# A change to a kernel

A Trainium2 kernel in raw Bass. Each change is traced through the code before it is run; then its result is given, and at the end why.

## The inputs

From the reference program:

~~~python
D_MODEL = 1024
BATCH = 1
SEQ = 256
DEPTH = 2
N_MEM = 256
EPS = 1e-6
A_WIDTH = D_MODEL // 2
A_CONV = 3
B_HEADS = 8
B_HEAD_DIM = D_MODEL // (2 * B_HEADS)
DILATED_PATTERN = ((128, 1), (512, 4), (2048, 16))
C_HEADS = 8
C_HEAD_DIM = D_MODEL // C_HEADS
C_CONV = 4
C_CHUNK = 64
X_HEADS = 4
X_HEAD_DIM = 64
D_FF = 2816
N_EXPERTS = 8
TOP_K = 2
D_FF_EXPERT = D_FF // 2
N_EVEN = (DEPTH + 1) // 2
N_ODD = DEPTH // 2
N_META = 16
BLOCK = 128
D_INNER = 2 * D_MODEL
SSD_HEAD_DIM = 64
SSD_HEADS = D_INNER // SSD_HEAD_DIM
SSD_GROUPS = 8
SSD_HEADS_PER_GROUP = SSD_HEADS // SSD_GROUPS
SSD_STATE = 128
CONV_WIDTH = 4
CONV_DIM = D_INNER + 2 * SSD_GROUPS * SSD_STATE
ATTN_HEAD_DIM = 64
ATTN_Q_HEADS = D_MODEL // ATTN_HEAD_DIM
ATTN_KV_HEADS = ATTN_Q_HEADS // 4
ATTN_REP = ATTN_Q_HEADS // ATTN_KV_HEADS
D_ATTN = ATTN_Q_HEADS * ATTN_HEAD_DIM
D_KV = ATTN_KV_HEADS * ATTN_HEAD_DIM
WINDOW = 128
ROPE_THETA = 10000.0
N_BRANCH = 2
D_FF_2 = 4 * D_MODEL
def setup_inputs(seed=0):
    out = dict(first_inputs(seed))
    for name, value in second_inputs(seed + 1).items():
        if name != "x":
            out[name + "_2"] = value
    return out
def setup_inputs(seed=0):
    import zlib
    import numpy as np
    out = dict(_drawn_inputs(seed))
    spreads = {}
    factors = {'norm_xattn': 8.0,
     'ev_k_norm': 2.894,
     'xa_q_norm': 2.935,
     'norm1_g_2': 3.955,
     'b_gate_2': 8.0,
     'conv_b_2': 8.0,
     'd_skip_2': 64.0,
     'ssd_norm_g_2': 5.996,
     'q_norm_g_2': 8.0,
     'k_norm_g_2': 8.0,
     'sinks_2': 26.243,
     'norm2_g_2': 2.953}
    for name, (base, spread) in spreads.items():
        noise = np.random.default_rng([zlib.crc32(name.encode()), seed]).standard_normal(out[name].shape)
        drawn = base * np.exp(spread * noise) if base else spread * noise
        out[name] = jnp.asarray(drawn.astype(out[name].dtype))
    for name, factor in factors.items():
        out[name] = (out[name] * factor).astype(out[name].dtype)
    return out
~~~

## The kernel

This version passes the check below. Parts that the changes do not touch are left out, as marked.

~~~python
from contextlib import ExitStack
import numpy as np
import concourse.bass as bass
from concourse import mybir
F32 = mybir.dt.float32
F32R = mybir.dt.float32r
U32 = mybir.dt.uint32
ALU = mybir.AluOpType
ACT = mybir.ActivationFunctionType
AX_X = mybir.AxisListType.X
P = 128
D = 1024
KD = D // P
SEQ = 256
EPS = 1e-6
NEG = -1e30
B_HEADS, B_DIM = 8, 64
# ... lines 18 to 32 left out
ATTN_HEADS, KV_HEADS, ATTN_DIM = 16, 4, 64
# ... lines 34 to 57 left out
        self.name, self.iters, self.slots, self.units, self.unit0 = name, iters, slots, units, unit0
# ... lines 59 to 70 left out
def plan_stream():
# ... lines 72 to 114 left out
    for seg in order:
        looped = seg.iters > 1
        assert not looped or len(seg.slots) % RING == 0
        seg.unit_base, seg.part_base, seg.slot_base = units_before, parts_before, slots_before
        n, nu, npart = len(seg.slots), len(seg.units), seg.parts
        seg.ring = [(position + j) % RING for j in range(n)]
# ... lines 121 to 126 left out
        seg.dram_base = slots_before - reread
# ... lines 128 to 131 left out
        seg.full0, seg.full_step, seg.ring_free0, seg.split_free0 = [], [], [], []
        for j, s in enumerate(seg.ring):
# ... lines 134 to 137 left out
            half = [i for i in range(n) if seg.buf[i] == seg.buf[j]]
# ... lines 139 to 157 left out
    for seg, after in zip(order, order[1:] + [None]):
        seg.after = after
        seg.split_cols = list(seg.slots)
# ... lines 161 to 175 left out
    a.after, b.after = b, seg.after
# ... lines 177 to 192 left out
    at, out = 0, {}
# ... lines 194 to 199 left out
        self.sem, self.base = sem, 0
    def at(self, n):
        return self.base + n
    def close(self, n):
        self.base += n
class Steps:
    def __init__(self, sem):
        self.sem, self.count = sem, 0
    def mark(self, ins):
        self.count += 1
        ins.then_inc(self.sem, 1)
        return self.count
# ... lines 212 to 226 left out
        self.split = self.sem("slot_split")
# ... lines 228 to 237 left out
        self.dve_steps = Steps(self.sem("dve_step"))
# ... lines 239 to 244 left out
        first = nc.lookup_mloc(self.router).addr + 4 * KD * N_EXPERTS
# ... lines 246 to 250 left out
        self.arena = sb("arena", [P, self.arena_cols])
# ... lines 252 to 269 left out
        self.ps = ctx.enter_context(nc.psum_tensor("ps", [P, 8, 512], F32))
    def sem(self, name):
        return self.ctx.enter_context(self.nc.semaphore(name))
    def counted(self, name):
        if name not in self.counts:
            self.counts[name] = Counted(self.sem(name))
        return self.counts[name]
    def par(self, name, first=0, n=1):
        at = self.par_at[name][0] + first
# ... lines 279 to 281 left out
    def con(self, name, first=0, n=None, rows=P):
        at, size = self.con_at[name]
        return self.consts[0:rows, at + first:at + first + (size if n is None else n)]
# ... lines 285 to 288 left out
    def area(self, at, *dims):
        n = int(np.prod(dims))
        assert at + n <= self.arena_cols, (at, n)
        v = self.arena[:, at:at + n]
        if len(dims) == 2:
            v = v.rearrange("p (a b) -> p a b", b=dims[1])
        elif len(dims) == 3:
            v = v.rearrange("p (a b c) -> p a b c", b=dims[1], c=dims[2])
        return v, at + n
# ... lines 298 to 333 left out
    high, low = (half[seg.buf[j]][:, 0:cols] for half in p.split_of(seg))
# ... lines 335 to 345 left out
def gemm(p, name, xs, T, act_unit=None, dve_unit=None, signals=(), pair=lambda j: j % 2, before=None,
         act_late=None, dve_late=None, beside=None, first=0, lead=None, lead_parts=None):
    for seg in p.plan[name]:
        nu = len(seg.units)
        @p.block.tensor
        def _(pe):
            def body(i):
                for j, unit in enumerate(seg.units):
# ... lines 354 to 363 left out
                    for s in used:
# ... lines 365 to 368 left out
                        for w, parts in ((p.wh, (0, 1)), (p.wl, (0,))):
                            if w is p.wl and s in seg.first_used[j]:
                                pe.wait_ge(p.split, number)
# ... lines 372 to 422 left out
def keep_clock(p, pe, n, bank=6):
# ... lines 424 to 449 left out
def norm(p, src, gain, gain0, T):
# ... lines 451 to 453 left out
    sums, means, roots, normed, high, low = (p.counted(s) for s in ("sums_ready", "means_ready", "roots_ready", "normed", "high_ready", "low_ready"))
# ... lines 455 to 465 left out
    def _(dve):
# ... lines 467 to 474 left out
        for c, ks in enumerate(pairs):
            dve.wait_ge(high.sem, high.at(c + 1))
            dve.tensor_tensor(x_low[:, ks], p.u[:, ks, 0:T], x_high[:, ks].bitcast(F32), ALU.subtract).then_inc(low.sem, 1)
# ... lines 478 to 480 left out
def unit_lead(p, pe, seg, bank, x, T, middle):
# ... lines 482 to 484 left out
    high, low = p.counted("high_ready"), p.counted("low_ready")
# ... lines 486 to 492 left out
    pe.wait_ge(p.split, seg.slot_base + s + 1)
    for c, chunk in enumerate(unit):
        for slot, k, col, xk, which in chunk:
# ... lines 496 to 503 left out
def unit_parts(p, pe, seg, bank, x, T, ready, done):
# ... lines 505 to 516 left out
    pe.wait_ge(p.split, seg.slot_base + s + 1)
    for c, chunk in enumerate(unit):
        for slot, k, col, xk, which in chunk:
            mm = pe.matmul(p.ps[:, bank + c, 0:T], p.wl[b][:, col:col + P], x[0][:, xk, 0:T], start=False, stop=(k == KD - 1))
    mm.then_inc(p.part_done, 1)
def to_tokens(p, src, n_chunks, tiles, dst):
    groups = [(i, o, n, c, min(4, n_chunks - c)) for i, (o, n) in enumerate(tiles) for c in range(0, n_chunks, 4)]
    turned, moved = p.counted("turned"), p.counted("moved")
    @p.block.tensor
    def _(pe):
        for g, (i, o, n, c0, m) in enumerate(groups):
            if g >= 4:
                pe.wait_ge(moved.sem, moved.at(g - 3))
# ... lines 530 to 533 left out
    def _(act):
        for g, (i, o, n, c0, m) in enumerate(groups):
            act.wait_ge(turned.sem, turned.at(g + 1))
            act.activation(dst[0:n, i, c0 * P:(c0 + m) * P], p.ps[0:n, 4 + g % 4, 0:m * P], ACT.Copy).then_inc(moved.sem, 1)
# ... lines 538 to 540 left out
def opening(p, x_tok, mem_tok, meta_tok, mem_x, memory, work):
    T = SEQ
    x_high, x_low = p.halves(T)
    sq = p.u[:, :, 0:T]
    turned, moved, squares, sums, means, roots, normed, high = (p.counted(s) for s in (
# ... lines 546 to 548 left out
    def _(pe):
        def turn(g, src, i, c0, n):
            if g >= 4:
                pe.wait_ge(moved.sem, moved.at(g - 3))
# ... lines 553 to 571 left out
    def _(act):
        def move(g, dst, c0, o, n):
            act.wait_ge(turned.sem, turned.at(g + 1))
            bank = p.ps[:, 4 + g % 4, :].rearrange("p (c t) -> p c t", t=P)
            act.activation(dst[:, c0:c0 + 4, o:o + n], bank[:, :, 0:n], ACT.Copy).then_inc(moved.sem, 1)
# ... lines 577 to 590 left out
    def _(dve):
        for g, (i, c0) in enumerate(groups):
            dve.wait_ge(moved.sem, moved.at(g + 1))
# ... lines 594 to 612 left out
    q, k, v, v_mem, v_tok, gains, q_scale, fill, conv, cat, at = work
    opening_products(p, mem_x, memory, q, k, v, v_mem, v_tok, at)
    opening_attention(p, q, k, v_mem, v_tok, gains, q_scale, fill, conv, cat, mem_x[0], at)
def opening_products(p, mem_x, memory, q, k, v, v_mem, v_tok, at):
    T = SEQ
    seg = p.plan["open"][0]
    N = len(seg.units)
    mem_sq, at = p.area(at, KD, T)
    mem_n, at = p.area(at, 2, 2, T)
    sq = p.work[:, 0:8 * T].rearrange("p (b k t) -> p b k t", b=4, k=2)
    rstd = p.rstd[:, 0:T]
    squares, sums, means, roots, normed, high, low = (p.counted(s) for s in (
        "squares_ready", "sums_ready", "means_ready", "roots_ready", "normed", "high_ready", "low_ready"))
    v_turned, v_taken = p.counted("v_turned"), p.counted("v_taken")
# ... lines 627 to 671 left out
    def _(act):
# ... lines 673 to 682 left out
        def high_part(i):
            ks = slice(2 * (i % 4), 2 * (i % 4) + 2)
            act.wait_ge(normed.sem, normed.at(i + 1))
            act.activation(mem_x[i // 4][0][:, ks], mem_n[:, i % 2], ACT.Copy).then_inc(high.sem, 1)
        for j in range(N):
            round_slot(p, act, *next_slot(seg, j, 0))
            if j == 0:
                for c in range(4):
                    ks = slice(2 * c, 2 * c + 2)
# ... lines 692 to 698 left out
            if j == 8:
                act.wait_ge(v_turned.sem, v_turned.at(1))
                for i in range(2):
                    act.activation(v_tok[:, i], p.ps[:, FREE + 2 * i, :], ACT.Copy).then_inc(v_taken.sem, 1)
            evict(j)
    @p.block.vector
    def _(dve):
# ... lines 706 to 710 left out
        def low_part(i):
            ks = slice(2 * (i % 4), 2 * (i % 4) + 2)
            dve.wait_ge(high.sem, high.at(i + 1))
            dve.tensor_tensor(mem_x[i // 4][1][:, ks], mem_n[:, i % 2], mem_x[i // 4][0][:, ks].bitcast(F32), ALU.subtract).then_inc(low.sem, 1)
        for j in range(N):
# ... lines 716 to 719 left out
            if j == 1:
                dve.wait_ge(roots.sem, roots.at(1))
                p.dve_steps.link(dve, dve.reciprocal(rstd, rstd))
            if 1 <= j <= 4:
# ... lines 724 to 727 left out
                for i in (2 * j - 2, 2 * j - 1):
                    low_part(i)
    for c, n in ((squares, 4), (sums, 1), (means, 1), (roots, 1), (normed, 8), (high, 8), (low, 8)):
        c.close(n)
def turn_memory(p, pe, v_mem, layer, bank):
    for i in range(2):
        for c in range(2):
            mm = pe.transpose(p.ps[:, bank, i * 256 + c * P:i * 256 + (c + 1) * P], v_mem[:, 2 * layer + c, i * P:(i + 1) * P], p.con("ident"))
    return mm
# ... lines 737 to 769 stand in the diff
        p.pool_steps.link(pool, pool.memset(padded[:, :, 0:A_CONV - 1], 0.0))
        pool.tensor_tensor(padded[:, :, A_CONV - 1:], gc, xc, ALU.mult).then_inc(gated.sem, 1)
    @p.block.tensor
    def _(pe):
        x = p.halves(T)
        def quarter(j, part):
            c = (part // 2,)
            if part % 2 == 0:
                unit_high(p, pe, seg, j, j % 2, x, T, cs=c, apart=False)
# ... lines 779 to 802 stand in the diff
        for c in range(2):
            mm = pe.matmul(p.ps[0:16, 5, 0:T], p.head_cols(2, 6 + c, 16), sq[:, 1, c], start=False, stop=(c == 1))
        mm.then_inc(sums.sem, 1)
        quarter(0, 1)
# ... lines 807 to 813 left out
        pe.wait_ge(v_taken.sem, v_taken.at(4))
        for c in range(8):
            mm = pe.matmul(p.ps[:, 4 + c // 2, c % 2 * T:(c % 2 + 1) * T], picks[:, c * P:(c + 1) * P], rows, start=True, stop=True)
            if c % 2:
# ... lines 818 to 841 stand in the diff
                    quarter(w // 4, w % 4)
        pe.wait_ge(moved.sem, moved.at(N))
        unit_high(p, pe, after, 0, SCORE, split, T, part=slice(6, 8))
        unit_low(p, pe, after, 0, SCORE, split, T)
        for j in range(1, 4):
            unit_high(p, pe, after, j, 0 if j % 2 else SCORE, split, T)
            unit_low(p, pe, after, j, 0 if j % 2 else SCORE, split, T)
    def start_of(j):
        w = 4 * j - PRE * 4 - 2
        return 0 if w <= 0 else w * N // (U * 4 - PRE * 4 - 2)
# ... lines 852 to 871 stand in the diff
        def cat_high_part(u):
            act.wait_ge(product.sem, product.at(u + 1))
            act.activation(split[0][:, 2 * u:2 * u + 2], cat[:, 2 * u:2 * u + 2], ACT.Copy).then_inc(cat_high.sem, 1)
        act.wait_ge(v_turned.sem, v_turned.at(2))
# ... lines 876 to 878 left out
        act.activation(rows, rows, ACT.Sqrt)
        act.activation(q_scale, q_scale, ACT.Sqrt).then_inc(roots.sem, 1)
        act.wait_ge(v_turned.sem, v_turned.at(3))
        act.activation(p.mem_v[:, 2:4], p.ps[:, 6, :].rearrange("p (i d) -> p i d", d=256), ACT.Copy).then_inc(v_taken.sem, 1)
# ... lines 883 to 901 stand in the diff
        for j in range(4):
            round_slot(p, act, *next_slot(after, j, 0))
            residual_high(p, act, after, j, "norm_xattn", 0)
    @p.block.vector
# ... lines 906 to 914 stand in the diff
        def taps(c):
            if c == 0:
                dve.wait_ge(gated.sem, gated.at(1))
            w = lambda t: p.par("ev_conv", t * 4 + c)
            p.dve_steps.link(dve, dve.tensor_scalar(cat[:, c], padded[:, c, 0:T], w(0), None, ALU.mult))
            for t in range(1, A_CONV):
                at = mark(dve.scalar_tensor_tensor(cat[:, c], padded[:, c, t:t + T], w(t), cat[:, c], ALU.mult, ALU.add))
                if t + 1 < A_CONV:
                    dve.wait_ge(sem, at)
        def gate_cat(u):
# ... lines 925 to 927 left out
            dve.wait_ge(sem, p.dve_steps.count)
# ... lines 929 to 932 left out
        def cat_low_part(u):
            v = slice(2 * u, 2 * u + 2)
            dve.wait_ge(cat_high.sem, cat_high.at(u + 1))
            dve.tensor_tensor(split[1][:, v], cat[:, v], split[0][:, v].bitcast(F32), ALU.subtract).then_inc(cat_low.sem, 1)
        dve.tensor_copy(picks.rearrange("r (c m) -> r c m", m=64), p.con("ident", n=16, rows=16)[:, :, None].to_broadcast([16, 16, 64]))
# ... lines 938 to 941 left out
        dve.tensor_scalar(q_scale, p.ps[:, 7, 0:16], B_DIM * EPS, None, ALU.add).then_inc(means.sem, 1)
        rest_slot(p, dve, *next_slot(seg, 0, 0))
        dve.wait_ge(roots.sem, roots.at(1))
        dve.reciprocal(q_scale, q_scale)
        dve.reciprocal(rows, rows).then_inc(inverse.sem, 1)
        rest_slot(p, dve, *next_slot(seg, 1, 0))
        dve.wait_ge(ready.sem, ready.at(1))
        for c in range(4):
            ins = scale_keys(k[:, c], gains[:, 0:1], c)
# ... lines 951 to 997 stand in the diff
        for j in range(4):
            rest_slot(p, dve, *next_slot(after, j, 0))
            dve.wait_ge(p.part_done, after.part_base + j + 1)
            b = 0 if j % 2 else SCORE
# ... lines 1002 to 1008 stand in the diff
        s.close(n)
    residual_close(p)
def residual_high(p, act, seg, j, gain, g0, src=None):
    src = p.h1 if src is None else src
    T = src.shape[-1]
    high, squares = p.counted("residual_high"), p.counted("residual_squares")
    act.wait_ge(p.unit_free, seg.unit_base + j + 1)
    for c in (2 * j, 2 * j + 1):
        ins = act.activation(p.halves(T)[0][:, c], src[:, c, 0:T], ACT.Copy, scale=p.par(gain, g0 + c))
    ins.then_inc(high.sem, 1)
    act.activation(p.u[:, 2 * j:2 * j + 2, 0:T], src[:, 2 * j:2 * j + 2, 0:T], ACT.Square).then_inc(squares.sem, 1)
def residual_low(p, dve, j, gain, g0, src=None):
    src = p.h1 if src is None else src
    T = src.shape[-1]
    high, low = p.counted("residual_high"), p.counted("residual_low")
    dve.wait_ge(high.sem, high.at(j + 1))
    x_high, x_low = p.halves(T)
    for c in (2 * j, 2 * j + 1):
        ins = dve.scalar_tensor_tensor(x_low[:, c], src[:, c, 0:T], p.par(gain, g0 + c), x_high[:, c].bitcast(F32), ALU.mult, ALU.subtract)
# ... lines 1028 to 1031 left out
def cross_attention(p, layer, late=None):
    T, X = SEQ, X_HEADS
    q_seg, o_seg = p.plan[f"xa_q{layer}"][0], p.plan[f"xa_o{layer}"][0]
    at = p.a0 + 12032
    q, at = p.area(at, 2, T)
    q_sq, at = p.area(at, 2, T)
    probs, at = p.area(at, X, 2, T)
    turned_p, at = p.area(at, X, 2, T)
    out, at = p.split_area(at, 2, T)
    small, at = p.area(at, 5, X, 2)
    q_scale, at = p.area(at, 2, X)
    spare, at = p.area(at, 4)
    peak, bias, den, inv = (small[:, i] for i in range(4))
    keys, values = p.mem_k[:, 2 * layer:2 * layer + 2], p.mem_v[:, 2 * layer:2 * layer + 2]
    low, squares = p.counted("residual_low"), p.counted("residual_squares")
    q_ok, sums, means, roots, scores, bias_ok, exp_ok, prob_ok, turn_ok, copy_ok, head_ok, high, out_low = (p.counted(s) for s in (
        "queries_ready", "sums_ready", "means_ready", "roots_ready", "scores_ready", "bias_ready", "exp_ready", "probs_ready", "probs_turned",
        "turned_ready", "heads_ready", "high_ready", "low_ready"))
# ... lines 1050 to 1053 left out
    def _(pe):
# ... lines 1055 to 1061 left out
        for part in range(3):
            pe.wait_ge(low.sem, low.at(part - 3))
            unit_high(p, pe, q_seg, 0, Q, x, T, part=slice(2 * part, 2 * part + 2))
            if part:
                row_squares(part - 1)
        unit_low(p, pe, q_seg, 0, Q, x, T, part=slice(0, 6))
        row_squares(2)
        pe.wait_ge(low.sem, low.at(0))
        unit_high(p, pe, q_seg, 0, Q, x, T, part=slice(6, 8))
        unit_low(p, pe, q_seg, 0, Q, x, T, part=slice(6, 8))
        row_squares(3).then_inc(rows_ok.sem, 1)
        def do_scores(i):
            for t in range(2):
                for h in (2 * i, 2 * i + 1):
                    lo = 64 * (h % 2)
                    mm = pe.matmul(p.ps[:, h, t * T:(t + 1) * T], q[lo:lo + 64, i, t * P:(t + 1) * P], keys[lo:lo + 64, i], start=True, stop=True)
            mm.then_inc(scores.sem, 1)
# ... lines 1079 to 1089 left out
        def do_turn(h):
            pe.wait_ge(prob_ok.sem, prob_ok.at(h + 1))
            for n in range(2):
                for t in range(2):
                    mm = pe.transpose(p.ps[:, 4 + h, n * T + t * P:n * T + (t + 1) * P], probs[:, h, t, n * P:(n + 1) * P], p.con("ident"))
            mm.then_inc(turn_ok.sem, 1)
        def do_heads(i):
            pe.wait_ge(copy_ok.sem, copy_ok.at(2 * i + 2))
            for n in range(2):
                for h in (2 * i, 2 * i + 1):
                    lo = 64 * (h % 2)
                    mm = pe.matmul(p.ps[lo:lo + 64, i, 0:T], values[:, n, 64 * h:64 * h + 64], turned_p[:, h, n], start=(n == 0), stop=(n == 1))
            mm.then_inc(head_ok.sem, 1)
# ... lines 1103 to 1112 left out
        pe.wait_ge(p.split, o_seg.slot_base + 1)
# ... lines 1114 to 1125 left out
    def _(act):
        round_slot(p, act, *next_slot(q_seg, 0, 0))
        act.wait_ge(p.part_done, q_seg.part_base + 1)
        bank = p.ps[:, Q:Q + 2, 0:T]
# ... lines 1130 to 1135 left out
        for h in range(X):
            act.wait_ge(bias_ok.sem, bias_ok.at(h + 1))
            for t in range(2):
                ins = act.activation(probs[:, h, t], p.ps[:, h, t * T:(t + 1) * T], ACT.Exp, bias=bias[:, h, t:t + 1], scale=q_scale[:, t, h:h + 1],
                                     accum_out=den[:, h, t:t + 1])
            ins.then_inc(exp_ok.sem, 1)
        for h in range(X):
            act.wait_ge(turn_ok.sem, turn_ok.at(h + 1))
            act.activation(turned_p[:, h], p.ps[:, 4 + h, :].rearrange("p (n t) -> p n t", t=T), ACT.Copy).then_inc(copy_ok.sem, 1)
        for i in range(2):
            act.wait_ge(head_ok.sem, head_ok.at(i + 1))
# ... lines 1147 to 1153 left out
    def _(dve):
        link = p.dve_steps.link
        def do_peak(h):
            dve.wait_ge(scores.sem, scores.at(h // 2 + 1))
            link(dve, dve.tensor_reduce(peak[:, h], p.ps[:, h, :].rearrange("p (t k) -> p t k", k=T), AX_X, ALU.max))
        def do_bias(h):
            dve.scalar_tensor_tensor(bias[:, h], peak[:, h], -1.0, q_scale[:, :, h], ALU.mult, ALU.mult).then_inc(bias_ok.sem, 1)
        def do_probs(h):
            dve.wait_ge(exp_ok.sem, exp_ok.at(h + 1))
            link(dve, dve.reciprocal(inv[:, h], den[:, h]))
            dve.tensor_tensor(probs[:, h], probs[:, h], inv[:, h][:, :, None].to_broadcast([P, 2, T]), ALU.mult).then_inc(prob_ok.sem, 1)
# ... lines 1165 to 1183 left out
        for i in range(2):
            dve.wait_ge(high.sem, high.at(i + 1))
            dve.tensor_tensor(out[1][:, i], p.ps[:, i, 0:T], out[0][:, i].bitcast(F32), ALU.subtract).then_inc(out_low.sem, 1)
# ... lines 1187 to 1203 left out
        mm = pe.matmul(p.ps[:, ROWS_BANK, 0:SEQ], p.con("ones"), p.u[:, c, 0:SEQ], start=(c == 0), stop=(c == KD - 1))
    mm.then_inc(sums.sem, 1)
def row_roots(p):
# ... lines 1207 to 1213 left out
    def _(dve):
# ... lines 1215 to 1217 left out
        dve.reciprocal(r, r).then_inc(inverse.sem, 1)
# ... lines 1219 to 1222 left out
def gated_hidden(p, gate, silu, prod, unit_base, chunk):
    r = p.rstd[:, 0:SEQ]
    scaled, gated, product, high, low = (p.counted(s) for s in ("gate_scaled", "gate_ready", "product_ready", "high_ready", "low_ready"))
# ... lines 1226 to 1237 left out
    def dve_late(dve, u, j):
        dve.wait_ge(high.sem, u + high.at(1))
        dve.tensor_tensor(chunk(1, u, j), prod[:, j % 2], chunk(0, u, j).bitcast(F32), ALU.subtract).then_inc(low.sem, 1)
# ... lines 1241 to 1248 left out
    T, kt = SEQ, D_FF // P
    hidden, at = p.split_area(p.a0, kt, T)
    silu, at = p.area(at, 2, T)
    prod, at = p.area(at, 2, T)
    gate, at = p.area(at, 2, T)
    first = p.plan["ff_gu"][0]
# ... lines 1255 to 1265 left out
    padded, at = p.area(at, 4, T + 3)
    acc, at = p.area(at, 4, T)
# ... lines 1268 to 1296 left out
def layer_odd(p):
    T, H, M, n = SEQ, C_HEADS, 2 * C_HEADS, DELTA_CHUNK
# ... lines 1299 to 1301 left out
    raw, at = p.area(p.a0, 24, T)
    gB, at = p.area(at, H, 2, n)
    DT, at = p.area(at, M, n)
    NT, at = p.area(at, M, n)
    attn, at = p.area(at, M, n)
# ... lines 1307 to 1310 left out
    small, _ = p.area(at_c, 7, H, 2)
# ... lines 1312 to 1325 left out
    v_tok = p.work[:, 0:M * n].rearrange("p (m t) -> p m t", t=n)
# ... lines 1327 to 1330 left out
    S, _ = p.area(at_s, H, n)
# ... lines 1332 to 1340 left out
    seg, after = p.plan["od_in"][0], p.plan["od_out"][0]
    U = len(seg.units)
# ... lines 1343 to 1349 left out
    exp_ok, R_ok, col_ok, rho_ok, c_ok, kk_ok, nt_ok, kq_ok, attn_ok = (p.counted(s) for s in (
# ... lines 1351 to 1355 left out
    turned, taken, y_raw, y_in, corner, full_ok = (p.counted(s) for s in (
# ... lines 1357 to 1360 left out
    sums, means, roots, inverse, spread, y_ok, high, low = (p.counted(s) for s in (
        "sums_ready", "means_ready", "roots_ready", "inverse_ready", "spread_ready", "heads_scaled", "high_ready", "low_ready"))
    block = lambda b: slice(64 * b, 64 * b + 64)
    group = lambda g: slice(G * g, G * g + G)
    half = lambda a: slice(8 * a, 8 * a + 8)
# ... lines 1366 to 1372 left out
    def _(pool):
# ... lines 1374 to 1376 left out
        pool.dma_start(gB.rearrange("p h c t -> p (h c) t"), p.gc_rows[None].to_broadcast([P, M, n])).then_inc(gB_in.sem, 16)
        pool.wait_ge(gB_in.sem, gB_in.at(16))
        for g in range(4):
# ... lines 1380 to 1382 left out
            pool.tensor_tensor(d, d, p.con("below")[:, None, :].to_broadcast([P, G, n]), ALU.add).then_inc(dt_ok.sem, 1)
# ... lines 1384 to 1428 left out
                pe.transpose(p.ps[0:M, 6, 0:n], flat(gc), p.con("ident")).then_inc(gc_turned.sem, 1)
# ... lines 1430 to 1669 left out
    def _(dve):
        link, mark, sem = p.dve_steps.link, p.dve_steps.mark, p.dve_steps.sem
# ... lines 1672 to 1862 left out
    h_tok, at = p.split_area(third, 2, D)
    xg, at = p.split_area(at, KD, SEQ)
    hidden, at = p.split_area(at, D_FFE // P, P)
# ... lines 1866 to 1871 left out
TOKEN_GROUPS = ((0, 0, 0, 4), (0, 1, 0, 5), (1, 0, 0, 2), (1, 1, 0, 3), (0, 0, 4, 6), (0, 1, 4, 7), (1, 0, 4, 4), (1, 1, 4, 5))
def token_copies(p, act, u):
    h_tok = expert_areas(p)[0]
    turned, moved = p.counted("turned"), p.counted("moved")
    for g in ((), (), (0, 1), (2, 3, 4, 5, 6, 7))[u]:
        half, t, c0, bank = TOKEN_GROUPS[g]
        act.wait_ge(turned.sem, turned.at(g + 1))
        act.activation(h_tok[half][:, t, c0 * P:(c0 + 4) * P], p.ps[:, bank, :], ACT.Copy).then_inc(moved.sem, 1)
def moe(p):
    T, E, N = SEQ, N_EXPERTS, EXPERT_TILES
    seg, before = p.plan["moe"][0], p.plan["xa_o1"][0]
# ... lines 1883 to 1886 left out
    hid, at = p.area(0, 3, 256)
    silu, at = p.area(at, 2, 256)
    ohT = p.arena_r[:, at:at + 2 * T].rearrange("p (e t) -> p e t", t=T)
    assert at + 2 * T <= 2048
    x, at = p.area(2048, 2, E)
    top, at = p.area(at, 2, E)
    idx, at = p.area(at, 2, 2)
    chosen, at = p.area(at, 4, E)
    mask, at = p.area(at, 2, E)
    place, at = p.area(at, 2, N)
    rw, at = p.area(at, 2, 1 + N)
    rws, at = p.area(at, 4, 1 + N)
    gap, at = p.area(at, 2, 1)
    w, at = p.area(at, 2, 2)
    shares, at = p.area(at, 4, E)
    over, at = p.area(at, 3, E)
    sel, at = p.area(at, OVERFLOW, E)
    prod, at = p.area(at, 2 * OVERFLOW, E)
    ids, at = p.area(at, OVERFLOW)
    spare, at = p.area(at, 4)
    assert at <= p.third
    by_choice = lambda v: v.rearrange("p (t c) e -> p t c e", c=2)
    logits, masked, counted, totals_in, tokens, sums, means, roots, gaps, exps, weighed, placed = (p.counted(s) for s in (
        "logits_ready", "choice_ready", "ranks_ready", "totals_taken", "turned", "sums_ready", "means_ready", "roots_ready", "logit_gaps_ready",
        "router_exp_ready", "weights_ready", "slots_ready"))
    moved, gathered, x_high, x_low, rows_raw, rows_ok = (p.counted(s) for s in (
        "moved", "tokens_gathered", "gathered_high", "gathered_low", "slot_rows_ready", "slot_rows_taken"))
    gated, turned, high, low = (p.counted(s) for s in ("gate_ready", "hidden_turned", "high_ready", "low_ready"))
# ... lines 1915 to 1935 left out
    def _(pe):
# ... lines 1937 to 1939 left out
        def turn_tokens(g):
            half, t, c0, bank = TOKEN_GROUPS[g]
# ... lines 1942 to 2012 left out
        def scatter(q, s, bank):
            tiles = pair_tiles(q)
# ... lines 2015 to 2035 left out
        def gate_up(t, j):
# ... lines 2037 to 2040 left out
            hi, lo = (v[:, :, t % 2 * P:t % 2 * P + P] for v in xg[t // 2 % 2])
# ... lines 2042 to 2337 left out
def layer_two(p, l):
    T = L2
    skip = N_META if l == 1 else 0
    S = T - skip
    xs, at = p.area(p.a0, 32, T)
    rows, at = p.area(at, 2, T)
# ... lines 2344 to 2347 left out
    H = SSD_HEADS
# ... lines 2349 to 2371 left out
    middle.after = earlier
# ... lines 2373 to 2379 left out
    M, W, A_META, COLS = N_META, SSD_R * SSD_P, 5, 6
    xdt0, at = p.area(at_q + 2216, W)
    xdec0, at = p.area(at, W)
    b_tok0, at = p.area(at, P)
    mt0, at = p.area(at, SSD_R, M)
# ... lines 2385 to 2403 left out
        ins = dve.tensor_tensor(heads(xdec0[0:M]), src, wide(ddec0[0:M, hs]), ALU.mult)
# ... lines 2405 to 2446 left out
    q, at = p.area(p.a0 + 48 * T, 8, T)
    kv, at = p.area(at, 4, T)
    gates, at = p.area(at, 16, S)
    y_split, _ = p.split_area(p.a0 + 16 * T, 16, S)
    v_tok = p.work[:, 0:768].rearrange("p (n d) -> p n d", d=256)
    k_turned = p.work[:, 768:768 + 2 * T].rearrange("p (k t) -> p k t", t=T)
    q_scale, _ = p.area(p.arena_cols - 48, 3, ATTN_HEADS)
# ... lines 2454 to 2456 left out
    split, _ = p.split_area(p.a0 + 16 * T, 8, S)
# ... lines 2458 to 2460 left out
def unit_high(p, pe, seg, j, bank, x, T, first=0, part=slice(None), cs=(0, 1), apart=True):
# ... lines 2462 to 2470 left out
        for slot, k, col, xk, which in unit[c][part]:
            for i in range(2):
                pe.matmul(unit_out(p, bank, c, T, apart), p.wh[b][:, col:col + P], x[i][:, xk, first:first + T], start=(k == 0 and i == 0), stop=False)
def unit_low(p, pe, seg, j, bank, x, T, first=0, part=slice(None), cs=(0, 1), apart=True):
# ... lines 2475 to 2485 left out
def mix(p, l, x, xs, rows, q, kv, gates, y_split, v_tok, k_turned, q_scale, skip, at, spare, early):
    T, S = L2, L2 - skip
    H, R, G, W = SSD_HEADS, SSD_R, SSD_GROUPS, SSD_R * SSD_P
    seg = p.plan[f"mix{l}"][0]
    N, M = len(seg.units), N_META
# ... lines 2491 to 2523 left out
    taken, meta_taken = p.counted("operands_taken"), p.counted("meta_operands_taken")
# ... lines 2525 to 2527 left out
    k_out, k_back, k_ok = p.counted("key_rows_out"), p.counted("key_rows_loaded"), p.counted("keys_ready")
# ... lines 2529 to 2538 left out
    def _(pool):
# ... lines 2540 to 2581 left out
        for j in range(LAST + 1):
# ... lines 2583 to 2594 left out
            if j == 16:
                pool.wait_ge(k_out.sem, k_out.at(16))
                for h in range(KV_HEADS):
                    lo = 64 * (h % 2)
# ... lines 2599 to 2603 left out
    def _(pe):
# ... lines 2605 to 2609 left out
        def meta_products(g):
            if not skip:
                for r in range(R):
                    lo = 64 * (r % 2)
                    pe.matmul(p.ps[lo:lo + 64, Y, W + r // 2 * M:W + r // 2 * M + M], xdt0[0:M, r * 64:(r + 1) * 64], mt0[0:M, r], start=True, stop=True)
            return pe.matmul(p.ps[:, ST, W:2 * W], b_tok0[0:M], xdec0[0:M], start=True, stop=True)
        def products(g, c):
            b = c
            state = s1 if c else s0
            for r in range(R):
                lo = 64 * (r % 2)
# ... lines 2621 to 2789 left out
    def _(dve):
        mark, sem = p.dve_steps.mark, p.dve_steps.sem
# ... lines 2792 to 2832 left out
        def low_part(g):
            cs = slice(2 * g, 2 * g + 2)
            dve.wait_ge(high.sem, high.at(g + 1))
            dve.tensor_tensor(y_split[1][:, cs], y[:, cs], y_split[0][:, cs].bitcast(F32), ALU.subtract).then_inc(lowered.sem, 1)
# ... lines 2837 to 2899 left out
def attention_down(p, l, q, kv, k_turned, v_tok, q_scale, skip, x, gates, S, at):
    HEADS = 2
    steps = [(hp, i) for hp in range(ATTN_HEADS // HEADS) for i, (first, _) in enumerate(CHUNKS2) if first >= skip]
    probs, at = p.area(at, 4, HEADS * (L2 + 1))
    probs = probs.rearrange("p b (h k) -> p b h k", h=HEADS)
    turned_p, at = p.area(at, 2, HEADS * 3 * P)
    turned_p = turned_p.rearrange("p b (h n t) -> p b h n t", h=HEADS, n=3)
    small, at = p.area(at, 4, 4, HEADS)
    assert at <= p.a0 + 16 * L2
    names = ("scores_ready", "scores_taken", "bias_ready", "exp_ready", "probs_ready", "probs_turned", "turned_ready", "heads_ready", "high_ready", "heads_moved")
    scores, taken, bias_ok, exp_ok, prob_ok, turn_ok, tcopy_ok, head_ok, high, moved = (p.counted(n) for n in names)
    seg = p.plan[f"ssd_down{l}"][0]
    N, U = len(steps), len(seg.units)
    SCORE, TURN, HEAD = 6, 4, 2
    lowered, scaled = p.counted("y_low_ready"), p.counted("heads_scaled")
    after = p.plan[f"attn_down{l}"][0]
    half = len(seg.units[0][0]) // 2
    def tiles(k):
        return CHUNKS2[:steps[k][1] + 1]
# ... lines 2919 to 2932 left out
    begins = [place[4 * j] for j in range(U)]
# ... lines 2934 to 2936 left out
    def _(pe):
        def do_scores(k):
            hp, i = steps[k]
# ... lines 2940 to 2949 left out
        def do_turn(k):
            nq, nk = sizes(k)
            pe.wait_ge(prob_ok.sem, prob_ok.at(k + 1))
            if k:
                pe.wait_ge(tcopy_ok.sem, tcopy_ok.at(k))
            for n, (o, rows) in enumerate(tiles(k)):
                for h in range(HEADS):
                    mm = pe.transpose(p.ps[0:rows, TURN + h, n * P:n * P + nq], probs[0:nq, k % 4, h, o:o + rows], p.con("ident", n=nq, rows=nq))
            mm.then_inc(turn_ok.sem, 1)
        def do_heads(k):
            hp = steps[k][0]
            nq, nk = sizes(k)
            g = hp // 2
            pe.wait_ge(tcopy_ok.sem, tcopy_ok.at(k + 1))
            if k >= 2:
                pe.wait_ge(moved.sem, moved.at(k - 1))
            last = len(tiles(k)) - 1
            for n, (o, rows) in enumerate(tiles(k)):
                for h in range(HEADS):
                    mm = pe.matmul(p.ps[64 * h:64 * h + 64, HEAD + k % 2, 0:nq], v_tok[0:rows, n, 64 * g:64 * g + 64], turned_p[0:rows, k % 2, h, n, 0:nq],
                                   start=(n == 0), stop=(n == last))
            mm.then_inc(head_ok.sem, 1)
# ... lines 2972 to 3006 left out
        def low_part(k):
            high_out, low_out = outputs(k)
            dve.wait_ge(high.sem, high.at(k + 1))
            dve.tensor_tensor(low_out, p.ps[:, HEAD + k % 2, 0:sizes(k)[0]], high_out.bitcast(F32), ALU.subtract).then_inc(moved.sem, 1)
# ... lines 3011 to 3058 left out
        def do_copy(k):
            nq, nk = sizes(k)
            act.wait_ge(turn_ok.sem, turn_ok.at(k + 1))
            if k >= 2:
                act.wait_ge(head_ok.sem, head_ok.at(k - 1))
            banks = p.ps[:, TURN:TURN + HEADS, 0:3 * P].rearrange("p h (n t) -> p h n t", t=P)
            full = len(tiles(k)) - 1
            ins = act.activation(turned_p[0:N_META, k % 2, :, 0, 0:nq], banks[0:N_META, :, 0, 0:nq], ACT.Copy)
            if full:
                ins = act.activation(turned_p[:, k % 2, :, 1:1 + full, 0:nq], banks[:, :, 1:1 + full, 0:nq], ACT.Copy)
            ins.then_inc(tcopy_ok.sem, 1)
        def do_out(k):
            hp, i = steps[k]
            first, nq = CHUNKS2[i]
            act.wait_ge(head_ok.sem, head_ok.at(k + 1))
            act.activation(p.halves(S)[0][:, hp, first - skip:first - skip + nq], p.ps[:, HEAD + k % 2, 0:nq], ACT.Copy).then_inc(high.sem, 1)
# ... lines 3075 to 3441 left out
~~~

## The check

Each version is built for the chip and then run in the instruction-level simulator with its race detector on. The run must end, and the outputs must be finite and agree with the reference within bounds. A version can fail by a data race, a semaphore race, a deadlock, NaN or inf, wrong values, a read of memory that it has not written, or a refusal by the build. The simulator fills memory that was never written with NaN and refuses most reads of bytes that still belong to an earlier tile.

## Change 1, to the kernel above

~~~diff
--- before.py
+++ after.py
@@ -737,33 +737,31 @@
 def opening_attention(p, q, k, v_mem, v_tok, gains, q_scale, fill, conv, cat, split, at):
     T = SEQ
     seg, opened, after = p.plan["fill"][0], p.plan["open"][0], p.plan["ev_out"][0]
-    probs, at = p.area(at, 4, T)
-    turned_p, at = p.area(at, 3, 2, P)
-    small, at = p.area(at, 4, 8)
-    masked, at = p.area(at, 3, T)
+    HEADS = 2
+    steps = [(hp, t) for hp in range(B_HEADS // HEADS) for t in range(2)]
+    probs, at = p.area(at, 4, HEADS, T)
+    turned_p, at = p.area(at, 3, HEADS * 2 * P)
+    turned_p = turned_p.rearrange("p b (h n t) -> p b h n t", h=HEADS, n=2)
+    small, at = p.area(at, 4, 4, HEADS)
     rows, at = p.area(at, T)
     rows = rows[0:16]
-    picks, at = p.area(at, 16 * 64)
-    picks = picks[0:16]
+    picks = turned_p.rearrange("p b h n t -> p (b h n t)")[0:16, 0:16 * 64]
     sq = p.work[:, 0:8 * T].rearrange("p (b k t) -> p b k t", b=4, k=2)
-    N, U = 16, len(seg.units)
+    N, U = len(steps), len(seg.units)
     SCORE, TURN, HEAD = 4, 2, 6
-    names = ("scores_ready", "masked_ready", "exp_ready", "probs_ready", "probs_turned", "turned_ready", "heads_ready", "heads_moved")
-    scores, mask_ok, exp_ok, prob_ok, turn_ok, tcopy_ok, head_ok, moved = (p.counted(n) for n in names)
+    names = ("scores_ready", "scores_taken", "bias_ready", "exp_ready", "probs_ready", "probs_turned", "turned_ready", "heads_ready", "heads_moved")
+    scores, taken, bias_ok, exp_ok, prob_ok, turn_ok, tcopy_ok, head_ok, moved = (p.counted(n) for n in names)
     high, v_turned, v_taken = p.counted("high_ready"), p.counted("v_turned"), p.counted("v_taken")
     sums, means, roots, inverse, spread, k_ok = (p.counted(s) for s in (
         "sums_ready", "means_ready", "roots_ready", "inverse_ready", "spread_ready", "keys_ready"))
     gated, product, cat_high, cat_low, ready = (p.counted(s) for s in ("conv_product_ready", "gated_product_ready", "cat_high", "cat_low", "gains_ready"))
     PRE = 2
-    begins = [4 * (j - PRE) for j in range(PRE, U)]
     gc, xc, padded = fill[:, 0:4], fill[:, 4:8], conv
-    def item(i):
-        h, t = i // 2, i % 2
-        lo = 64 * (h % 2)
-        return h, t, lo, slice(t * P, (t + 1) * P)
+    def tiles(i):
+        return steps[i][1] + 1
     def outs(i):
-        h, t, lo, tok = item(i)
-        return [o[lo:lo + 64, 4 + h // 2, tok] for o in split]
+        hp, t = steps[i]
+        return [o[:, 4 + hp, t * P:(t + 1) * P] for o in (split[0], split[1])]
     @p.block.gpsimd
     def _(pool):
         pool.wait_ge(p.unit_free, seg.unit_base + 4)
@@ -779,24 +777,32 @@
             else:
                 unit_low(p, pe, seg, j, j % 2, x, T, cs=c, apart=False)
         def do_scores(i):
-            h, t, lo, tok = item(i)
-            if i >= 2:
-                pe.wait_ge(mask_ok.sem, mask_ok.at(i - 1))
-            pe.matmul(p.ps[:, SCORE + i % 2, 0:T], q[lo:lo + 64, h // 2, tok], k[lo:lo + 64, h // 2], start=True, stop=True).then_inc(scores.sem, 1)
+            hp, t = steps[i]
+            if i:
+                pe.wait_ge(taken.sem, taken.at(i))
+            for h in range(HEADS):
+                half = slice(64 * h, 64 * h + 64)
+                mm = pe.matmul(p.ps[:, SCORE + h, 0:tiles(i) * P], q[half, hp, t * P:(t + 1) * P], k[half, hp, 0:tiles(i) * P], start=True, stop=True)
+            mm.then_inc(scores.sem, 1)
         def do_turn(i):
             pe.wait_ge(prob_ok.sem, prob_ok.at(i + 1))
             if i >= 2:
                 pe.wait_ge(tcopy_ok.sem, tcopy_ok.at(i - 1))
-            for n in range(2):
-                mm = pe.transpose(p.ps[:, TURN + i % 2, n * P:(n + 1) * P], probs[:, i % 4, n * P:(n + 1) * P], p.con("ident"))
+            for h in range(HEADS):
+                for n in range(tiles(i)):
+                    at = (2 * h + n) * P
+                    mm = pe.transpose(p.ps[:, TURN + i % 2, at:at + P], probs[:, i % 4, h, n * P:(n + 1) * P], p.con("ident"))
             mm.then_inc(turn_ok.sem, 1)
         def do_heads(i):
-            h, t, lo, tok = item(i)
+            hp, t = steps[i]
             pe.wait_ge(tcopy_ok.sem, tcopy_ok.at(i + 1))
             if i >= 2:
                 pe.wait_ge(moved.sem, moved.at(i - 1))
-            for n in range(2):
-                mm = pe.matmul(p.ps[lo:lo + 64, HEAD + i % 2, 0:P], v_tok[:, n, 64 * h:64 * h + 64], turned_p[:, i % 3, n], start=(n == 0), stop=(n == 1))
+            for n in range(tiles(i)):
+                for h in range(HEADS):
+                    at = 64 * (HEADS * hp + h)
+                    mm = pe.matmul(p.ps[64 * h:64 * h + 64, HEAD + i % 2, 0:P], v_tok[:, n, at:at + 64], turned_p[:, i % 3, h, n],
+                                   start=(n == 0), stop=(n == tiles(i) - 1))
             mm.then_inc(head_ok.sem, 1)
         quarter(0, 0)
         pe.wait_ge(p.unit_free, opened.unit_base + 9)
@@ -818,24 +824,22 @@
                 mm.then_inc(spread.sem, 1)
         for part in range(2):
             quarter(2, part)
-        pe.wait_ge(k_ok.sem, k_ok.at(1))
+        pe.wait_ge(k_ok.sem, k_ok.at(2))
         do_scores(0)
-        for i in range(N + 4):
+        for i in range(N + 3):
+            if 2 <= i < N + 2:
+                do_turn(i - 2)
+            if i >= 3:
+                if i == 3:
+                    pe.wait_ge(k_ok.sem, k_ok.at(3))
+                do_heads(i - 3)
             if i + 1 < N:
-                if i == 0:
-                    pe.wait_ge(k_ok.sem, k_ok.at(2))
                 do_scores(i + 1)
-            if 3 <= i < N + 3:
-                do_turn(i - 3)
-            if i >= 4:
-                if i == 4:
-                    pe.wait_ge(k_ok.sem, k_ok.at(3))
-                do_heads(i - 4)
             if N <= i < N + 2:
                 if i == N:
-                    pe.wait_ge(mask_ok.sem, mask_ok.at(N))
+                    pe.wait_ge(taken.sem, taken.at(N))
                     pe.wait_ge(cat_low.sem, cat_low.at(2))
-                    pe.wait_ge(moved.sem, moved.at(N - 5))
+                    pe.wait_ge(moved.sem, moved.at(4))
                 unit_high(p, pe, after, 0, SCORE, split, T, part=slice(0, 6), cs=(i - N,))
             for w in range(PRE * 4 + 2, U * 4):
                 if (w - PRE * 4 - 2) * N // (U * 4 - PRE * 4 - 2) == i:
@@ -852,20 +856,21 @@
     @p.block.scalar
     def _(act):
         def do_exp(i):
-            act.wait_ge(mask_ok.sem, mask_ok.at(i + 1))
-            if i >= 4:
-                act.wait_ge(turn_ok.sem, turn_ok.at(i - 3))
-            act.activation(probs[:, i % 4], masked[:, i % 3], ACT.Exp, bias=small[:, i % 4, 1:2], accum_out=small[:, i % 4, 2:3]).then_inc(exp_ok.sem, 1)
+            sm = small[:, i % 4]
+            act.wait_ge(bias_ok.sem, bias_ok.at(i + 1))
+            for h in range(HEADS):
+                v = probs[:, i % 4, h, 0:tiles(i) * P]
+                ins = act.activation(v, v, ACT.Exp, bias=sm[:, 1, h:h + 1], accum_out=sm[:, 2, h:h + 1])
+            ins.then_inc(exp_ok.sem, 1)
         def do_copy(i):
             act.wait_ge(turn_ok.sem, turn_ok.at(i + 1))
             if i >= 3:
                 act.wait_ge(head_ok.sem, head_ok.at(i - 2))
-            bank = p.ps[:, TURN + i % 2, 0:2 * P].rearrange("p (n t) -> p n t", t=P)
-            act.activation(turned_p[:, i % 3], bank, ACT.Copy).then_inc(tcopy_ok.sem, 1)
+            bank = p.ps[:, TURN + i % 2, :].rearrange("p (h n t) -> p h n t", h=HEADS, t=P)
+            act.activation(turned_p[:, i % 3, :, 0:tiles(i)], bank[:, :, 0:tiles(i)], ACT.Copy).then_inc(tcopy_ok.sem, 1)
         def do_out(i):
-            lo = item(i)[2]
             act.wait_ge(head_ok.sem, head_ok.at(i + 1))
-            act.activation(outs(i)[0], p.ps[lo:lo + 64, HEAD + i % 2, 0:P], ACT.Copy).then_inc(high.sem, 1)
+            act.activation(outs(i)[0], p.ps[:, HEAD + i % 2, 0:P], ACT.Copy).then_inc(high.sem, 1)
         def evict(j):
             act.wait_ge(p.part_done, seg.part_base + j + 1)
             act.activation(fill[:, 2 * j:2 * j + 2], p.ps[:, j % 2, :].rearrange("p (c t) -> p c t", t=T), ACT.Copy).then_inc(p.unit_free, 1)
@@ -883,19 +888,19 @@
         evict(0)
         round_slot(p, act, *next_slot(seg, 1, 0))
         evict(1)
-        for i in range(N + 4):
-            if 3 <= i < N + 3:
-                do_copy(i - 3)
+        for i in range(N + 3):
+            if 2 <= i < N + 2:
+                do_copy(i - 2)
             if i < N:
                 do_exp(i)
-            if i >= 4:
-                do_out(i - 4)
+            if i >= 3:
+                do_out(i - 3)
             for j in range(2, U):
                 if start_of(j) == i:
                     if 3 <= j <= 4:
                         evict(j - 1)
                     round_slot(p, act, *next_slot(seg, j, 0))
-            if i == start_of(5) + 2:
+            if i == N - 1:
                 cat_high_part(0)
             if i == N:
                 cat_high_part(1)
@@ -906,9 +911,8 @@
     def _(dve):
         mark, sem = p.dve_steps.mark, p.dve_steps.sem
         def low_part(i):
-            lo = item(i)[2]
             dve.wait_ge(high.sem, high.at(i + 1))
-            dve.tensor_tensor(outs(i)[1], p.ps[lo:lo + 64, HEAD + i % 2, 0:P], outs(i)[0].bitcast(F32), ALU.subtract).then_inc(moved.sem, 1)
+            dve.tensor_tensor(outs(i)[1], p.ps[:, HEAD + i % 2, 0:P], outs(i)[0].bitcast(F32), ALU.subtract).then_inc(moved.sem, 1)
         def scale_keys(dst, gain, c):
             dve.wait_ge(spread.sem, spread.at(c // 2 + 1))
             return dve.scalar_tensor_tensor(dst, dst, gain, p.ps[:, 4 + c // 2, c % 2 * T:(c % 2 + 1) * T], ALU.mult, ALU.mult)
@@ -951,47 +955,49 @@
             if c in (1, 3):
                 ins.then_inc(k_ok.sem, 1)
         dve.wait_ge(p.tables_loaded, 16)
-        for i in range(N + 5):
+        for i in range(N + 4):
             if i < N:
-                h, t, lo, tok = item(i)
+                hp, t = steps[i]
+                v, sm = probs[:, i % 4, :, 0:tiles(i) * P], small[:, i % 4]
                 dve.wait_ge(scores.sem, scores.at(i + 1))
-                if i >= 3:
-                    dve.wait_ge(exp_ok.sem, exp_ok.at(i - 2))
-                m, sm = masked[:, i % 3], small[:, i % 4]
-                masked_at = mark(dve.scalar_tensor_tensor(m, p.ps[:, SCORE + i % 2, 0:T], q_scale[:, 8 * t + h:8 * t + h + 1],
-                                                          p.con("dilated", t * T, T), ALU.mult, ALU.add))
-            if 2 <= i < N + 2:
-                osm = small[:, (i - 2) % 4]
-                dve.wait_ge(exp_ok.sem, exp_ok.at(i - 1))
-                inverse_at = mark(dve.reciprocal(osm[:, 4:5], osm[:, 2:3]))
-            if i < N:
-                dve.wait_ge(sem, masked_at)
-                max_at = mark(dve.tensor_reduce(sm[:, 0:1], m, AX_X, ALU.max))
-            if 2 <= i < N + 2:
-                dve.wait_ge(sem, inverse_at)
-                v = probs[:, (i - 2) % 4]
-                dve.tensor_scalar(v, v, osm[:, 4:5], None, ALU.mult).then_inc(prob_ok.sem, 1)
+                if i >= 4:
+                    dve.wait_ge(turn_ok.sem, turn_ok.at(i - 3))
+                for h in range(HEADS):
+                    at = 8 * t + HEADS * hp + h
+                    ins = dve.scalar_tensor_tensor(v[:, h], p.ps[:, SCORE + h, 0:tiles(i) * P], q_scale[:, at:at + 1],
+                                                   p.con("dilated", t * T, tiles(i) * P), ALU.mult, ALU.add)
+                    if h == 0:
+                        mark(ins)
+                ins.then_inc(taken.sem, 1)
+                dve.wait_ge(sem, p.dve_steps.count)
+                dve.wait_ge(taken.sem, taken.at(i + 1))
+                max_at = mark(dve.tensor_reduce(sm[:, 0], v, AX_X, ALU.max))
+            if 1 <= i < N + 1:
+                osm, ov = small[:, (i - 1) % 4], probs[:, (i - 1) % 4, :, 0:tiles(i - 1) * P]
+                dve.wait_ge(exp_ok.sem, exp_ok.at(i))
+                inverse_at = mark(dve.reciprocal(osm[:, 3], osm[:, 2]))
             if i < N:
                 dve.wait_ge(sem, max_at)
-                dve.tensor_scalar(sm[:, 1:2], sm[:, 0:1], -1.0, None, ALU.mult).then_inc(mask_ok.sem, 1)
+                dve.tensor_scalar(sm[:, 1], sm[:, 0], -1.0, None, ALU.mult).then_inc(bias_ok.sem, 1)
+            if 1 <= i < N + 1:
+                dve.wait_ge(sem, inverse_at)
+                dve.tensor_tensor(ov, ov, osm[:, 3][:, :, None].to_broadcast([P, HEADS, tiles(i - 1) * P]), ALU.mult).then_inc(prob_ok.sem, 1)
             if i < 2:
                 for c in (4 + 2 * i, 5 + 2 * i):
                     ins = scale_keys(p.mem_k[:, c - 4], gains[:, 1 + i:2 + i], c)
                 if i == 1:
                     ins.then_inc(k_ok.sem, 1)
-            if i >= 5:
-                low_part(i - 5)
+            if i >= 4:
+                low_part(i - 4)
             for j in range(2, U):
                 if start_of(j) == i - 1:
                     rest_slot(p, dve, *next_slot(seg, j, 0))
-            first = start_of(4) + 2
-            if first <= i < first + 4:
-                taps(i - first)
-            if i == start_of(5) + 2:
+            for c in {N - 3: (0,), N - 2: (1, 2), N - 1: (3,)}.get(i, ()):
+                taps(c)
+            if i == N - 1:
                 gate_cat(0)
-            if i == start_of(5) + 3:
+            if i == N:
                 cat_low_part(0)
-            if i == N:
                 gate_cat(1)
             if i == N + 1:
                 cat_low_part(1)
@@ -1002,7 +1008,7 @@
             v = p.h1[:, 2 * j:2 * j + 2, 0:T]
             dve.tensor_tensor(v, p.ps[:, b:b + 2, 0:T], v, ALU.add).then_inc(p.unit_free, 1)
             residual_low(p, dve, j, "norm_xattn", 0)
-    for s in (scores, mask_ok, exp_ok, prob_ok, turn_ok, tcopy_ok, head_ok, high, moved):
+    for s in (scores, taken, bias_ok, exp_ok, prob_ok, turn_ok, tcopy_ok, head_ok, high, moved):
         s.close(N)
     for s, n in ((v_turned, 3), (v_taken, 4), (sums, 1), (means, 1), (roots, 1), (inverse, 1), (spread, 4), (k_ok, 3), (gated, 1),
                  (product, 2), (cat_high, 2), (cat_low, 2), (ready, 1)):
~~~

### Trace

1. The diff, in order.
   - Setup: an item becomes a head pair and a token tile (`steps`, N=8). `probs` is 4×2×256, `turned_p` 3×512, `small` 4×4×2. `masked` goes, and `picks` becomes a view of `turned_p`. `mask_ok` splits into `taken` and `bias_ok`.
   - PE: scores write banks 4 and 5 per item, turns use banks 2/3, heads use banks 6/7. The first k wait becomes 2, and the loop is N+3 trips with turn, heads, scores in that order.
   - ACT: `do_exp` works in place, `do_copy` lags by 2, `do_out` by 3, and `cat_high_part(0)` moves to i=N-1.
   - DVE: masking goes straight into `probs`, the reciprocal and scaling lag by 1, `low_part` by 4, and taps and gates move.
   - The close list swaps `mask_ok` for `taken, bias_ok`.

2. Space. Old: 1024+768+32+768+256+1024 = 3872 columns. New: 2048+1536+32+256 = 3872. There is no growth. `picks` needs 1024 of 1536 columns and fits.

3. Does `picks` at offsets 2048..3072 hit live data? `opening_products` starts `mem_sq` (2048) and `mem_n` (1024) at the same `at`, so `picks` now covers all of `mem_n`. The `mem_n` readers are `high_part` on ACT and `low_part` on DVE. `low_part(7)` waits `high.at(8)`, so every ACT read is done before DVE reaches the `tensor_copy` into `picks`; DVE's own reads need a wait or an explicit drain as well, which the left-out lines likely hold. `rows` moves to 3616..3872, past `mem_n`. Likely closed.

4. Can `do_copy(0)` overwrite `picks` before the spread matmuls read it? It waits `turn_ok.at(1)`, attached to transposes issued after all eight spread matmuls. The Trainium skill's tensor-engine page says MATMULs start and complete in program order. Closed.

5. Banks 4..7 at the start. `scale_keys` reads bank 4 for c=0,1 and bank 5 for c=2,3, and `k_ok` rises after c=1 and c=3. `do_scores(0)` now writes both banks after `k_ok.at(2)`. c=4..7 read banks 6 and 7 in DVE trips 0 and 1, then give `k_ok` 3, which PE awaits at i=3 before `do_heads(0)`. DVE trip 1 needs scores 2 and exp 1, both supplied at i=0. No cycle.

6. Score reuse. `do_scores(i)` waits `taken.at(i)`, set by the h=1 instruction of item i-1. The h=0 read came before it on DVE's FIFO queue. The two heads use row tiles 0:64 and 64:128, which could collide in one bank, but they write banks 4 and 5.

7. Heads. h=0 writes partitions 0:64 and h=1 64:128 of one bank, interleaved over n. By the PSUM page a start clears only the bank × quadrants written, so the pair's groups are independent. `moved.at(i-1)` frees the bank of item i-2. DVE's low read waits `high`, so ACT and DVE do not read the bank together.

8. Turns. Columns are (2h+n)·128, at most 512. The copy view `(h n t)` has the same order. With tiles=1, columns 0:128 and 256:384 are written, and only n=0 is copied and read. No unwritten column is read. `turned_p` slot i%3 waits `head_ok.at(i-2)`, item i-3.

9. `probs` and `small`. DVE item 4 waits `turn_ok.at(1)`, so item 0 has been transposed. The h=0 write is marked and waited, and the h=1 write is waited through `taken.at(i+1)`, before the `tensor_reduce`. Exp waits `bias_ok`; the reciprocal waits `exp_ok.at(i)` for item i-1; the scaling waits `inverse_at`. `small` index 3 exists. For slot reuse, item i's accumulator write waits `bias_ok.at(i+1)`, after the old denominator was read.

10. Values. The scale column 8t+2hp+h equals the old 8t+head. `outs` maps to chunk 4+hp, all partitions, matching the old halves. Mask columns are t·256 onward, 128 for t=0 and 256 for t=1. Tile 0 drops keys 128..255, which is right if "dilated" is causal. That table is left out; causality is likely, since the odd-sized split by tile is the change's purpose, but it stays unproved.

11. Fill quarters. Twelve fill chunks fit U=6, with 14 remaining quarters. (w-10)·8//14 gives trips 0,0,1,1,2,2,3,4,4,5,5,6,6,7. `start_of` for j=2..5 is 0,1,3,5.
    - The pre-loop calls use `next_slot` for 0 and 1, so taking it as the following slot, slot 3 is rounded at ACT 0 and lowered at DVE 1, used at PE 1.
    - Slot 4: ACT 1 and DVE 2, used from PE 3.
    - Slot 5: ACT 3 and DVE 4, used from PE 5. Its split buffer's unit 3 ends at PE 2.
    - The next segment's slot: ACT 5 needs unit 4, whose last quarter is at PE 5 after `do_scores(6)`; that needs only DVE 5's start. No cycle.

12. Middle trip, PE 5. `do_turn(3)` needs probabilities from DVE 4. `do_heads(2)` needs `do_copy(2)` at ACT 4 and `moved.at(1)` from DVE 4. `do_scores(6)` needs `taken.at(6)` from DVE 5, whose scores came from PE 4. DVE 4's `low_part(0)` needs ACT 3's `do_out(0)`, hence PE 3. All point backwards or to earlier instructions.

13. Convolution and gates. Taps run at DVE 5, 6, 6, 7. `gated` needs the first four units evicted, the last at ACT 3. `gate_cat(0)` at DVE 7 feeds `cat_high_part(0)` at the end of ACT 7; DVE 7 needs only ACT 6's exp and out. Unit 5 ends at PE 7 and `gate_cat(1)` is at DVE 8, then `cat_high_part(1)` at ACT 8 and `cat_low_part(1)` at DVE 9. The bodies of `gate_cat` are partly left out.

14. PE 8 waits `cat_low.at(2)`. Before that wait it issues `do_turn(6)` and `do_heads(5)`, which is what ACT 8's `do_copy(6)` and `do_out(5)` and DVE 9's `low_part(5)` need. So DVE 9 arrives. `moved.at(4)` covers items 0..3, chunks 4 and 5, exactly what `part=slice(0, 6)` adds to `cat`. `taken.at(N)` frees banks 4 and 5.

15. Last trips. PE 10 does `do_heads(7)`, with the copy from ACT 9 and `moved.at(6)` from DVE 9. ACT 10 does `do_out(7)` and DVE 11 `low_part(7)`, so `moved.at(8)` is met. Every counter in the close list reaches 8, and `bias_ready` is closed before `cross_attention` uses it.

16. Legality. The broadcast `[P,2,n]`, the reduce to `[P,2]`, and `[P,1]` bias and accumulator are all formed consistently. Each masking instruction has one PSUM tensor input. The nested `at` names are local; a hidden DVE line reading the outer `at` is not visible.

17. Weighing. The riskiest access is `picks` laid over `mem_n` and `turned_p`; `low_part(7)`'s wait and `turn_ok.at(1)` close it, apart from DVE's own reads of `mem_n`. The residual doubt is the causal mask and hidden lines. The forecast is a pass.

Verdict before the run: it passes the check (chance of passing: 88 in 100).

### Result

The version passed the check. It also gave the right result on a Trainium2 chip.

## Why change 1 passed

A near version failed with a data race:

~~~text
RaceCondition: Single-core race (core 0)
WRITE(arena) without proper synchronization with prior op READ(arena) which is PE instruction #535, but this WRITE is only synchronized with PE instructions through #518.
Prior Instruction I-2106 :  PE Matmult wait:S[v_taken]>=2 out=[dt.float32@ps_set+2048:[[4096, 128], [1, 128]]] in=[dt.float32@consts_set:[[3037, 128], [1, 128]], dt.float32@arena_set+20480:[[21632, 128], [1, 128]]] start_tensor_calc=True stop_tensor_calc=True is_transpose=True tile_size=(128, 128) tile_position=(0, 0) 
Current Instruction I-3083 : DVE TensorCopy out=[dt.float32@arena_set+20256:[[21632, 16], [1, 1024]]] in=[dt.float32@consts_set:[[3037, 16], [1, 16], [0, 64]]] 
~~~

From that version to this one:

~~~diff
--- before.py
+++ after.py
@@ -746,6 +746,5 @@
     rows, at = p.area(at, T)
     rows = rows[0:16]
-    picks, at = p.area(at, 16 * 64)
-    picks = picks[0:16]
+    picks = turned_p.rearrange("p b h n t -> p (b h n t)")[0:16, 0:16 * 64]
     sq = p.work[:, 0:8 * T].rearrange("p (b k t) -> p b k t", b=4, k=2)
     N, U = len(steps), len(seg.units)
~~~

The easiest break is where `picks` lies. The near version takes it by `p.area(at, 16 * 64)` after the enlarged scratch. Its TensorCopy writes arena columns 20256 to 21280, reading the message's offsets as elements. Counting back through `probs` 2048, `turned_p` 1536, `small` 32 and `rows` 256, the scratch starts at 16384.

The prior instruction is a PE transpose that waits for `v_taken` 2, writes bank 4 and reads columns 20480 to 20608. It is likely the one in `turn_memory`, whose source is `v_mem`. The DVE was synchronized with PE only through #518 and that read is #535, so nothing kept the write behind it.

This version has `picks = turned_p.rearrange(...)[0:16, 0:16 * 64]`, columns 18432 to 19456. The scratch ends at 20256, below 20480. The kernel before the change also totalled 3872 columns with its own `picks`, which protected it.

The reused columns held `mem_n`. `low_part` waits for `high` before the last read, which covers ACT's reads; DVE's own reads must also be known complete before the copy into `picks`, likely through waits in left-out lines. `do_copy(0)` waits for `turn_ok.at(1)`, incremented by a transpose issued after the spread matmuls, and matmuls complete in program order by the tensor-engine page. The deciding rule, from the message, is that a write must be ordered after an earlier read of the same bytes.

The trace in hindsight. The forecast was right. Steps 2 to 4 decided it: the total stays 3872 columns, and the `picks` view is safe against `mem_n` and against `do_copy(0)`. Step 2 compared totals only and did not name the live buffer beyond the scratch (likely `v_mem`), which is what the near version hit; with `picks` separate the total would be 4896. Step 10 rested on a guess that "dilated" is causal; the result settles that dropping keys 128 to 255 for tile 0 keeps the values within bounds. Step 13 rested on left-out lines of `gate_cat`, step 16 on possible hidden uses of `at`, and step 11 on how `next_slot` numbers slots; the pass settles these for the checker, and the chip gave the right result.

To carry over. When a change enlarges scratch areas carved in sequence from one arena, compare the new end column with buffers still being read beyond it. When a buffer is laid over another to save space, check the last read of the old contents and the first overwrite of the new.
